# A change to a kernel

A Trainium2 kernel in raw Bass. Each change is traced through the code before it is run; then its result is given, and at the end why.

## The inputs

From the reference program:

~~~python
D_MODEL = 1024
BATCH = 1
SEQ = 1024
DEPTH = 1
N_HEADS_A = 8
N_KV_HEADS_A = 2
HEAD_DIM_A = 64
GROUP_A = N_HEADS_A // N_KV_HEADS_A
N_IDX_HEADS = 4
IDX_DIM = 64
TOPK_MAX = 256
N_HEADS_B = 8
Q_LORA = 384
KV_LORA = 256
NOPE_DIM = 64
ROPE_DIM = 32
V_DIM_B = 64
ROPE_THETA = 10000.0
D_FF = 4 * D_MODEL
PLE_DIM = 256
Q_BLOCK = 128
EPS = 1e-6
IN_SIZES = (
    N_HEADS_A * HEAD_DIM_A,
    N_KV_HEADS_A * HEAD_DIM_A,
    N_KV_HEADS_A * HEAD_DIM_A,
    N_IDX_HEADS * IDX_DIM,
    IDX_DIM,
    N_IDX_HEADS,
    Q_LORA,
    KV_LORA,
    ROPE_DIM,
    D_MODEL,
    D_MODEL,
)
D_IN = sum(IN_SIZES)
kernel_name = "hybrid_dsa_mla_gated_block"
_drawn_inputs = setup_inputs
def setup_inputs(seed: int = 0) -> dict:
    key = jax.random.key(seed)
    ks = jax.random.split(key, 20)
    x = jax.random.normal(ks[0], (BATCH, SEQ, D_MODEL), jnp.float32)
    p = jax.random.normal(ks[1], (DEPTH, BATCH, SEQ, PLE_DIM), jnp.float32)
    offsets = jax.random.randint(ks[2], (BATCH, 1), 0, 4096, dtype=jnp.int32)
    positions = (jnp.arange(SEQ, dtype=jnp.int32)[None, :] + offsets).astype(jnp.int32)
    L = DEPTH
    return {
        "x": x,
        "p": p,
        "positions": positions,
        "g_mix": _gain(ks[3], (L, D_MODEL)),
        "w_in": _dense(ks[4], (L, D_MODEL, D_IN), D_MODEL),
        "g_cq": _gain(ks[5], (L, Q_LORA)),
        "w_uq": _dense(ks[6], (L, Q_LORA, N_HEADS_B * (NOPE_DIM + ROPE_DIM)), Q_LORA),
        "g_ckv": _gain(ks[7], (L, KV_LORA)),
        "w_ukv": _dense(ks[8], (L, KV_LORA, N_HEADS_B * (NOPE_DIM + V_DIM_B)), KV_LORA),
        "w_pa": _dense(ks[9], (L, N_HEADS_A * HEAD_DIM_A, D_MODEL), N_HEADS_A * HEAD_DIM_A),
        "w_pb": _dense(ks[10], (L, N_HEADS_B * V_DIM_B, D_MODEL), N_HEADS_B * V_DIM_B),
        "w_out": _dense(ks[11], (L, D_MODEL, D_MODEL), D_MODEL),
        "g_mlp": _gain(ks[12], (L, D_MODEL)),
        "w_ff1": _dense(ks[13], (L, D_MODEL, D_FF), D_MODEL),
        "w_ff2": _dense(ks[14], (L, D_FF, D_MODEL), D_FF),
        "g_ple": _gain(ks[15], (L, D_MODEL)),
        "w_ple_gate": _dense(ks[16], (L, D_MODEL, D_MODEL), D_MODEL),
        "w_ple": _dense(ks[17], (L, PLE_DIM, D_MODEL), PLE_DIM),
        "g_final": _gain(ks[18], (D_MODEL,)),
    }
def setup_inputs(seed=0):
    import zlib
    import numpy as np
    out = dict(_drawn_inputs(seed))
    spreads = {}
    factors = {'g_cq': 8.0, 'g_ckv': 8.0, 'g_mlp': 3.407, 'g_ple': 8.0, 'g_final': 2.895}
    for name, (base, spread) in spreads.items():
        noise = np.random.default_rng([zlib.crc32(name.encode()), seed]).standard_normal(out[name].shape)
        drawn = base * np.exp(spread * noise) if base else spread * noise
        out[name] = __import__('jax').numpy.asarray(drawn.astype(out[name].dtype))
    for name, factor in factors.items():
        out[name] = (out[name] * factor).astype(out[name].dtype)
    return out
~~~

## The kernel

This version passes the check below. Parts that the changes do not touch are left out, as marked.

~~~python
# ... lines 1 to 3 stand in the diff
P = 128
F32 = mybir.dt.float32
F32R = mybir.dt.float32r
BF16 = mybir.dt.bfloat16
I32 = mybir.dt.int32
ALU = mybir.AluOpType
ACT = mybir.ActivationFunctionType
AXIS = mybir.AxisListType
HEADS, HEAD_DIM = 8, 64
KV_HEADS_A = 2
IDX_HEADS = 4
TOPK = 256
NOPE, ROPE = 64, 32
THETA = 10000.0
EPS = 1e-6
NEG = -1e30
LOWEST = -3e38
SCALE_A = HEAD_DIM ** -0.5
SCALE_B = (NOPE + ROPE) ** -0.5
# ... lines 23 to 27 left out
KT, WCOL = 4, 256
class Place:
    def __init__(self):
        self.slabs = self.groups = self.turns = 0
        self.i, self.per = None, (0, 0, 0)
        self.more = [0, 0]
    def loop(self, i, slabs=0, groups=0, turns=0):
        assert slabs % 2 == 0 and groups % 2 == 0
        self.i, self.per = i, (slabs, groups, turns)
        self.start = (self.slabs, self.groups, self.turns)
    def end(self, trips):
        now = (self.slabs, self.groups, self.turns)
        assert tuple(n - s for n, s in zip(now, self.start)) == self.per, (now, self.start, self.per)
        self.slabs, self.groups, self.turns = (n + p * (trips - 1) for n, p in zip(now, self.per))
        self.i, self.per = None, (0, 0, 0)
# ... lines 43 to 49 left out
    def group(self, slabs=0, turn=False):
        n, per = self.groups, self.per[1]
        self.groups += 1
        self.slabs += slabs
        if turn or not slabs:
            self.turns += 1
            done = ("turn", self.value(self.turns, self.per[2]))
        else:
            done = ("slab", self.value(self.slabs, self.per[0]))
        return n % 2, done, self.value(n // 2, per // 2), self.value(n // 2 + 1, per // 2)
def build(nc, x, p, positions, g_mix, w_in, g_cq, w_uq, g_ckv, w_ukv, w_pa, w_pb, w_out, g_mlp, w_ff1, w_ff2,
          g_ple, w_ple_gate, w_ple, g_final, out):
    _, S, D = x.shape
    FF = w_ff1.shape[2]
    QL, KVL, PL = w_uq.shape[1], w_ukv.shape[1], w_ple.shape[1]
    TT = S // P
    DT = D // P
    QT, KVT = QL // P, KVL // P
    HALF = S // 2
# ... lines 69 to 77 left out
    GATES_N = 2 * D // (2 * WCOL)
    OUT_N = D // (2 * WCOL)
    CHUNK = 4
    FFN = FF // (CHUNK * P)
    KEYS = [(i + 1) * P for i in range(TT)]
    SC_AT = [sum(KEYS[:i]) for i in range(TT)]
    SELECT_FROM = TOPK // P
# ... lines 85 to 87 left out
    gates_d = nc.dram_tensor("gates_scratch", (2 * D // P, P, S), F32, kind="Internal").ap()
    rope_d = nc.dram_tensor("rope_scratch", (2, P, S), F32, kind="Internal").ap()
    ctx = ExitStack()
    with ctx:
        K = 1024
        base = (nc.sbuf_base + 31) // 32 * 32
        def at(name, off, shape, dt=F32):
            return nc.alloc_sbuf_tensor_at(name, [P] + shape, dt, offset=base + off)
        W_AT, NX, R1, R2, T = 0, 24 * K, 88 * K, 136 * K, 182 * K
        MISC = 198 * K
# ... lines 98 to 115 left out
        rms_c = at("rms_c", R1 + 40 * K, [2, S])
# ... lines 117 to 119 left out
        sc = at("sc", R2, [sum(KEYS)])
# ... lines 121 to 132 left out
        rope_a = at("rope_a", T, [S])
        rope_k = at("rope_k", T + 4 * K, [S])
        rope_r = at("rope_r", T + 8 * K, [S])
        rope_cos, rope_sin = at("rope_cos", T + 4 * K, [S]), at("rope_sin", T + 8 * K, [S])
# ... lines 137 to 145 stand in the diff
        inv_f = at("inv_f", NX + 58 * K, [TT, HEADS])
        inv_hl = at("inv_hl", NX + 58 * K + 256, [TT, 2, HEADS], F32R)
        pick = at("pick", NX + 59 * K, [HEADS])
        inv_t = at("inv_t", NX + 60 * K, [S], F32R)
        sig_ab = at("sig_ab", T, [2, 2, S])
        xs = at("xs", T, [2, TT, WCOL])
# ... lines 152 to 165 stand in the diff
        cols = at("cols", small, [COLS])
# ... lines 167 to 173 left out
        eps_c = col("eps")
# ... lines 175 to 180 left out
        shift_c = col("shift", 4)
        neg_pos = col("neg_pos", TT)
        q_norm = col("q_norm", TT)
        kv_norm = col("kv_norm", TT)
# ... lines 185 to 193 left out
        def bank(b, n=1):
            return ps[:, b:b + n, :].rearrange("p b n -> p (b n)")
        def tile_ps(half, j, n=1):
            return bank(4 * half + 2 * j, 2 * n)
        def sem(name):
            return ctx.enter_context(nc.semaphore(name))
        raw_loaded = [sem("raw_loaded0"), sem("raw_loaded1")]
        hi_ready, lo_ready = sem("hi_ready"), sem("lo_ready")
        slab_used, turn_done = sem("slab_used"), sem("turn_done")
        psum_free = [sem("psum_free0"), sem("psum_free1")]
# ... lines 204 to 207 left out
        consts_half = sem("consts_half")
        consts_ready = sem("consts_ready")
# ... lines 210 to 231 left out
        near_masked = sem("near_masked")
        dist_ready = sem("dist_ready")
# ... lines 234 to 239 left out
        c_sum = sem("c_sum")
        gate_ready = sem("gate_ready")
        gate_saved = sem("gate_saved")
# ... lines 243 to 245 left out
        kr_w_loaded = sem("kr_w_loaded")
# ... lines 247 to 253 stand in the diff
        unit_dve = sem("unit_dve")
# ... lines 255 to 266 left out
        m_hi_done = sem("m_hi_done")
# ... lines 268 to 273 stand in the diff
        hid_sq = sem("hid_sq")
        hid_hi_done = sem("hid_hi_done")
        hid_lo_done = sem("hid_lo_done")
# ... lines 277 to 286 left out
        def complete(eng, done):
            eng.wait_ge(turn_done if done[0] == "turn" else slab_used, done[1])
        def freed(eng, half, count):
            if not isinstance(count, int) or count > 0:
                eng.wait_ge(psum_free[half], count)
        def flat(slab):
            return slab[:, :, :].rearrange("q k c -> q (k c)")
# ... lines 294 to 306 stand in the diff
        LATENTS = [(cq[:, k, :], cq_lo[:, k, :], cq_hi[:, k, :], rms_c[:, 0, :], k == 0, max(k - 1, 0), g_cq_c[:, k:k + 1])
                   for k in range(QT)]
        LATENTS += [(ckv[:, k, :], ckv_lo[:, k, :], ckv_hi[:, k, :], rms_c[:, 1, :], k == 0, QT - 1, g_ckv_c[:, k:k + 1])
                    for k in range(KVT)]
        def free_count(g):
            return g // 2 + 1
        PAIRS = HEADS // 2
        ORDER = [(TT - 1 - g, g) for g in reversed(range(TT // 2))]
        STEPS = [(br, i, p) for br in "BA" for big, small in ORDER for p in range(PAIRS) for i in (big, small)]
        N = len(STEPS)
        NB = N // 2
        BANK_BLOCKS = HALF // P
        RING = 3
        S_BANK, PV_BANK = 4, 3
# ... lines 321 to 339 left out
        for half in range(2):
# ... lines 341 to 347 left out
        def turned_after(n, e):
# ... lines 349 to 356 stand in the diff
            engine.wait_ge(unit_act if UNITS[u][0] == "act" else unit_dve, UNITS[u][1])
        def sums_of(br):
            at0 = TT * HEADS * "BA".index(br)
# ... lines 360 to 367 left out
        def _(sp):
            at_ = Place()
            def load(src, nk=KT, n=WCOL):
                s, first, num, _ = at_.slab()
# ... lines 372 to 462 left out
            with sp.Fori(0, FFN) as i:
# ... lines 464 to 466 left out
                for j in range(4):
                    load(f2[bass.ds(i * (CHUNK * P), CHUNK * P), j * WCOL:(j + 1) * WCOL]
                         .rearrange("(k q) c -> q k c", q=P))
                at_.end(FFN)
# ... lines 471 to 477 stand in the diff
                freed(sp, g % 2, free_count(g))
# ... lines 479 to 482 left out
        def _(pool):
            at_ = Place()
            with nc.allow_non_contiguous_dma(reason="gain and position columns, one float per partition"):
# ... lines 486 to 499 stand in the diff
                    s, _, num, _ = at_.slab()
                    pool.wait_ge(hi_ready, num + 1)
                    pool.tensor_tensor(w_lo[s][:, :, :], w_raw[s][:, :, :], w_hi[s][:, :, :].bitcast(F32),
                                       ALU.subtract).then_inc(lo_ready, 1)
            lo_parts(2)
            pool.wait_ge(near_dist, SELECT_FROM)
            for i in range(SELECT_FROM):
                diag = sc[:, SC_AT[i] + i * P:SC_AT[i] + KEYS[i]]
                pool.affine_select(out=diag, in_=diag, compare_op=ALU.is_ge, fill=-NEG, base=0,
                                   pattern=[[-1, P]], channel_multiplier=1).then_inc(near_masked, 1)
            lo_parts(4)
            for i in range(SELECT_FROM, TT):
                diag = sc[:, SC_AT[i] + i * P:SC_AT[i] + KEYS[i]]
                pool.wait_ge(rel_used, IDX_HEADS * (i - SELECT_FROM + 1))
                pool.affine_select(out=diag, in_=diag, compare_op=ALU.is_ge, fill=LOWEST, base=0,
                                   pattern=[[-1, P]], channel_multiplier=1).then_inc(far_masked, 1)
            lo_parts(8)
            def latent_lo(c):
# ... lines 518 to 520 left out
                if not first:
                    pool.wait_ge(c_sq, c + 1)
                    if before >= 1:
                        pool.wait_ge(c_sum, before)
                    pool.tensor_tensor(total, total, stage[:, :], ALU.add).then_inc(c_sum, 1)
# ... lines 526 to 532 left out
            def lo_loop(trips, n):
                with pool.Fori(0, trips) as i:
                    at_.loop(i, n, 0)
# ... lines 536 to 541 stand in the diff
                pool.tensor_tensor(yb_lo[:, k, :], yb[:, k, :], yb_hi[:, k, :].bitcast(F32),
                                   ALU.subtract).then_inc(yb_split, 1)
            pool.wait_ge(norm_ready, 2)
            pool.memset(ones[:, :], 1.0).then_inc(ones_again, 1)
# ... lines 546 to 549 left out
        def _(act):
            at_ = Place()
            ahead = Place()
            steps = [0]
            def link(ins):
                steps[0] += 1
                ins.then_inc(act_step, 1)
                act.wait_ge(act_step, steps[0])
            def hi_parts(k, dmas=1):
                for _ in range(k):
                    s, first, num, filled = ahead.slab(dmas)
                    act.wait_ge(raw_loaded[s], filled)
                    if first >= 2:
                        act.wait_ge(slab_used, num - 1)
                    act.activation(w_hi[s][:, :, :], w_raw[s][:, :, :], ACT.Copy).then_inc(hi_ready, 1)
            def group(slabs=0):
                half, done, _, free = at_.group(slabs)
                complete(act, done)
                return half
# ... lines 569 to 651 left out
            act.activation(va[:, :, :].rearrange("q t n -> q (t n)"), bank(4 * half, 2), ACT.Copy).then_inc(
# ... lines 653 to 659 left out
            hi_parts(2)
# ... lines 661 to 676 stand in the diff
                    complete(act, done)
                    for t in range(2):
                        n = 2 * j + t
# ... lines 680 to 694 stand in the diff
            act.wait_ge(kr_in, 1)
            act.sem_inc(psum_free[half], 1)
            hi_parts(2, QT)
            half = group(1)
            act.activation(qr[:, :, :].rearrange("q u n -> q (u n)"), bank(4 * half, 4), ACT.Copy).then_inc(qr_in, 1)
            act.wait_ge(qr_in, 1)
            act.sem_inc(psum_free[half], 1)
# ... lines 702 to 732 left out
            def take_y(n):
                br, i, p = STEPS[n]
                act.wait_ge(pv_done, n + 1)
                act.activation(y_of(br)[:, p, i * P:(i + 1) * P], bank(PV_BANK)[:, 0:P],
                               ACT.Copy).then_inc(y_copied, 1)
            for n in range(N + 3):
                if n >= 3:
                    take_y(n - 3)
                for e in range(2):
                    if 1 <= n <= N:
                        copy_turned(n - 1, e)
                    if n < N:
# ... lines 745 to 754 stand in the diff
                    copy_inv("B")
                if n == N + 1:
                    copy_inv("A")
                if n in YB_HI_AT:
                    k = YB_HI_AT.index(n)
                    act.wait_ge(y_norm, 2 * YT)
                    act.activation(yb_hi[:, k, :], yb[:, k, :], ACT.Copy).then_inc(yb_hi_done, 1)
            for p in range(PAIRS):
                act.wait_ge(y_norm, 2 * YT + 2 * (p + 1))
                act.activation(ya_hi[:, p, :], ya[:, p, :], ACT.Copy).then_inc(y_hi_done, 1)
# ... lines 765 to 771 left out
            def norm_hi_part(gain, k):
                act.activation(n2_hi[:, bass.ds(k, 1), :].rearrange("q a n -> q (a n)"),
                               h[:, bass.ds(k, 1), :].rearrange("q a n -> q (a n)"), ACT.Copy,
                               scale=gain[:, bass.ds(k, 1)]).then_inc(norm_hi, 1)
            with act.Fori(0, OUT_N) as i:
                at_.loop(i, 4, 2, 2)
                ahead.loop(i, 4)
                for j in range(2):
                    hi_parts(2)
                    half, _, _, free = at_.group(2, turn=True)
                    freed(act, half, free)
                    act.activation(gated[:, :, :], h[:, bass.ds(i * 4 + 2 * j, 2), :], ACT.Square).then_inc(h_sq, 1)
                    for t in range(2):
                        norm_hi_part(g_mlp_c, i * 4 + (2 * j + t))
# ... lines 786 to 822 stand in the diff
                freed(act, half, free)
                for k in (2 * q, 2 * q + 1):
                    if k >= 2:
                        act.wait_ge(sq_ready, SQ3 + k - 1)
# ... lines 827 to 835 stand in the diff
                act.activation(tmp[:, q % 2, :, :], tmp[:, q % 2, :, :], ACT.Sigmoid).then_inc(gate_fn, 1)
# ... lines 837 to 839 left out
            for t in range(TT):
# ... lines 841 to 846 left out
                act.activation(rstd_c[:, t % 2:t % 2 + 1], ss_c[:, t % 2:t % 2 + 1], ACT.Sqrt,
                               bias=eps_c, scale=1.0 / D).then_inc(fin_std, 1)
        @block.vector
        def _(dve):
            at_ = Place()
            steps = [0]
            def link(ins):
                steps[0] += 1
                ins.then_inc(dve_step, 1)
                dve.wait_ge(dve_step, steps[0])
            def group(slabs=0, turn=False):
                half, done, _, free = at_.group(slabs, turn)
                complete(dve, done)
                return half
# ... lines 861 to 903 left out
            for arg, quarter in ((rope_r[lo:hi, :], 0.25), (stage[lo:hi, :], 0.0)):
# ... lines 905 to 908 left out
                link(dve.scalar_tensor_tensor(arg, turns, -TWO_PI_2, arg, ALU.mult, ALU.add))
# ... lines 910 to 916 stand in the diff
            dve.tensor_scalar(w_tok[:, :, :].rearrange("q t h -> q (t h)"), bank(7)[:, 0:TT * IDX_HEADS],
# ... lines 918 to 1020 left out
            def scale_y(br, p):
                dve.wait_ge(y_copied, y_steps(br, p))
                for half in range(2):
                    u = UNIT_AT["spread", br, p, half]
                    dve.wait_ge(turned, u + 1)
# ... lines 1026 to 1029 left out
            for n in range(N + 1):
                for e in range(2):
                    if n == N:
                        break
                    br, i, p = STEPS[n]
# ... lines 1035 to 1052 stand in the diff
                if n >= 1:
                    copy_turned(n - 1)
                if n == NB + 2:
                    dve.wait_ge(pv_done, NB)
# ... lines 1057 to 1087 left out
            dve.memset(sq_sum[:, :], 0.0).then_inc(sq_ready, 1)
            with dve.Fori(0, OUT_N) as i:
                at_.loop(i, 4, 2, 2)
                for j in range(2):
                    half = group(2, turn=True)
                    dve.tensor_copy(h[:, bass.ds(i * 4 + 2 * j, 2), :].rearrange("q a n -> q (a n)"),
                                    bank(4 * half, 4)).then_inc(psum_free[half], 1)
                    dve.wait_ge(h_sq, i * 2 + (j + 1))
                    dve.tensor_tensor(gated[:, 0, :], gated[:, 0, :], gated[:, 1, :], ALU.add).then_inc(sq_pair, 1)
                    dve.wait_ge(sq_pair, i * 2 + (j + 1))
# ... lines 1098 to 1107 stand in the diff
                dve.scalar_tensor_tensor(n2_lo[:, k, :], h[:, k, :], gain[:, k:k + 1],
# ... lines 1109 to 1120 stand in the diff
                    for t in range(2):
                        dve.scalar_tensor_tensor(tmp[:, j, t, :], tile_ps(half, t), 0.0, rms[:, :], ALU.max,
                                                 ALU.mult).then_inc(relu_ready if t == 0 else psum_free[half], 1)
                    for t in range(2):
                        n = 2 * j + t
                        dve.wait_ge(hid_hi_done, i * 4 + (n + 1))
                        dve.tensor_tensor(hid_lo[:, n, :], tmp[:, j, t, :], hid_hi[:, n, :].bitcast(F32),
                                          ALU.subtract).then_inc(hid_lo_done, 1)
# ... lines 1129 to 1139 left out
            for q in range(4):
                add_out(q)
                for k in (2 * q, 2 * q + 1):
                    dve.wait_ge(h_sq, 4 + k + 1)
                    if k >= 1:
                        dve.wait_ge(sq_ready, SQ3 + k)
                        dve.tensor_tensor(sq_sum[:, :], sq_sum[:, :], tmp[:, 1, k % 2, :], ALU.add).then_inc(sq_ready, 1)
                    else:
# ... lines 1148 to 1154 stand in the diff
                    dve.tensor_tensor(tmp[:, q % 2, t, :], tile_ps(half, t), rms[:, :], ALU.mult).then_inc(
                        gate_in if t == 0 else psum_free[half], 1)
# ... lines 1157 to 1160 left out
                dve.tensor_tensor(gate, gate, bank(4 * half, 4), ALU.mult).then_inc(psum_free[half], 1)
# ... lines 1162 to 1164 left out
            for t in range(TT):
                half, _, _, _ = at_.group()
# ... lines 1167 to 1174 left out
        def _(pe):
            at_ = Place()
            def group():
                half, _, before, _ = at_.group()
                freed(pe, half, before)
                return half
            def product(half, tiles, slabs, moving, open_=False, first_wait=None, after=None):
                total = sum(nk for nk in slabs)
                k = 0
                for nk in slabs:
                    s, _, num, _ = at_.slab()
                    pe.wait_ge(lo_ready, num + 1)
                    for kk in range(nk):
                        if first_wait:
                            first_wait(k)
                        xh, xl = moving(k)
                        for j, (c, w) in enumerate(tiles):
                            wh, wl = w_hi[s][:, kk, c:c + w], w_lo[s][:, kk, c:c + w]
                            for wm, xm, a, z in ((wh, xh, True, False), (wh, xl, False, False), (wl, xh, False, True)):
                                for t in range(2):
                                    last = pe.matmul(bank(4 * half + 2 * j + t)[0:w, :], wm,
                                                     xm[:, t * HALF:(t + 1) * HALF],
                                                     start=(k == 0 and a), stop=(k == total - 1 and z and not open_))
                        if after:
                            after(k)
                        k += 1
                    last.then_inc(slab_used, 1)
            FULL = ((0, P), (P, P))
            normed = lambda k: (n_hi[:, k, :], n_lo[:, k, :])
            residual = lambda k: (n2_hi[:, k, :], n2_lo[:, k, :])
# ... lines 1205 to 1211 stand in the diff
                                 start=True, stop=True)
            last.then_inc(col_done, 1)
            for t in range(TT):
# ... lines 1215 to 1219 left out
                last.then_inc(turn_done, 1)
# ... lines 1221 to 1252 left out
            freed(pe, VA_GROUP % 2, (VA_GROUP - 2) // 2 + 1)
            for t in range(TT):
                last = pe.transpose(bank(4 * half, 2)[:, t * P:(t + 1) * P], va_features[:, t * P:(t + 1) * P], ident[:, :])
# ... lines 1256 to 1261 stand in the diff
            for c in range(2):
                for t in range(2):
                    last = pe.matmul(bank(4 * half + 2 * c + t), ones[:, :], rms_c[:, c, t * HALF:(t + 1) * HALF],
                                     start=True, stop=True)
            last.then_inc(turn_done, 1)
            half = group()
            freed(pe, SUM_GROUP % 2, free_count(SUM_GROUP))
            for c in range(2):
                for t in range(TT):
# ... lines 1271 to 1281 stand in the diff
                    for t, o in enumerate(outs):
                        ins = pe.matmul(o, w, xs2[x][:, t * HALF:(t + 1) * HALF], start=first and a, stop=last and z)
# ... lines 1284 to 1292 left out
            for k0 in range(2):
                s, _, num, _ = at_.slab()
# ... lines 1295 to 1334 left out
            for g in range(2):
# ... lines 1336 to 1345 left out
                if g == 0:
                    last.then_inc(turn_done, 1)
# ... lines 1348 to 1352 left out
            def scores_b(n):
                _, i, p = STEPS[n]
                q = slice(i * P, (i + 1) * P)
                chunks = [(c, min(HALF, KEYS[i] - c)) for c in range(0, KEYS[i], HALF)]
                own, other = (qr, qr_other) if p % 2 == 0 else (qr_other, qr)
# ... lines 1358 to 1364 stand in the diff
                for e in range(2):
                    for lower, (c, w) in enumerate(chunks):
# ... lines 1367 to 1391 stand in the diff
            def turn_probs(n):
                for e, half, u in turn_units(n):
                    pe.wait_ge(prob_ready, 2 * n + e + 1)
# ... lines 1395 to 1399 left out
                    last.then_inc(turned, 1)
            def sum_values(n):
                br, i, p = STEPS[n]
# ... lines 1403 to 1446 left out
            for i in range(DT // 2):
# ... lines 1448 to 1456 left out
                product(half, FULL, (KT,), lambda k: (ya_hi[:, k, :], ya_lo[:, k, :]),
                        first_wait=(lambda k: pe.wait_ge(y_split, k + 1)) if i == 0 else None)
            with pe.Fori(0, OUT_N) as i:
                at_.loop(i, 4, 2, 2)
                for j in range(2):
                    half = group()
                    product(half, FULL, (KT, KT), lambda k: (merged_hi[:, k, :], merged_lo[:, k, :]), open_=True,
                            first_wait=lambda k: pe.wait_ge(m_lo_done, k // 2 + 1))
                    pe.wait_ge(xs_loaded[j], i * 16 + 16)
                    for c in range(2):
                        for t in range(TT):
                            last = pe.matmul(bank(4 * half + 2 * c, 2)[:, t * P:(t + 1) * P],
                                             xs[:, j, t, c * P:(c + 1) * P], ident[:, :], start=False,
                                             stop=(t % 4 == 3))
# ... lines 1471 to 1484 stand in the diff
                for t in range(TT):
# ... lines 1486 to 1507 stand in the diff
            for t in range(TT):
                half = group()
                for k in range(DT):
                    last = pe.transpose(bank(4 * half, 2)[:, k * P:(k + 1) * P], h[:, k, t * P:(t + 1) * P], ident[:, :])
                last.then_inc(turn_done, 1)
# ... lines 1513 to 1529 left out
~~~

## The check

Each version is built for the chip and then run in the instruction-level simulator with its race detector on. The run must end, and the outputs must be finite and agree with the reference within bounds. A version can fail by a data race, a semaphore race, a deadlock, NaN or inf, wrong values, a read of memory that it has not written, or a refusal by the build. The simulator fills memory that was never written with NaN and refuses most reads of bytes that still belong to an earlier tile.

## Change 1, to the kernel above

~~~diff
--- before.py
+++ after.py
@@ -1,3 +1,4 @@
+import itertools
 from contextlib import ExitStack
 import concourse.bass as bass
 from concourse import mybir
@@ -137,9 +138,9 @@
         rope_t = at("rope_t", T, [S])
         perm = at("perm", T + 12 * K, [P])
         kr = at("kr", MISC + 4 * K, [S])
-        prob_b = [at(f"prob_b{e}", T + 4 * e * K, [S]) for e in range(2)]
+        prob_b = [at(f"prob_b{j}", T + 4 * j * K, [S]) for j in range(4)]
         prob_a = [at(f"prob_a{j}", NX + 4 * j * K, [S]) for j in range(4)]
-        prob_tb = [at(f"prob_tb{j}", off, [S]) for j, off in enumerate((T + 8 * K, T + 12 * K, R1 + 28 * K, R1))]
+        prob_tb = [at(f"prob_tb{j}", R1 + 4 * j * K, [S]) for j in range(4)]
         prob_ta = [at(f"prob_ta{j}", NX + (32 + 4 * j) * K, [S]) for j in range(4)]
         ya = at("ya", NX + 16 * K, [YT, S])
         spread = at("spread", NX + 56 * K, [YT, 2, HEAD_DIM], F32R)
@@ -152,14 +153,13 @@
         tmp = at("tmp", T, [2, 2, S])
         pos_f = at("pos_f", MISC, [S])
         rms = at("rms", MISC, [S])
+        mask = at("mask", MISC, [S])
         va_features = at("va_features", MISC + 4 * K, [S])
         sq_sum = at("sq_sum", MISC + 4 * K, [S])
         gfin_row = at("gfin_row", MISC + 4 * K, [D])
         m = MISC + 8 * K
         ident = at("ident", m, [P])
         ones = at("ones", m + 512, [P])
-        ident_b = at("ident_b", m + 1024, [P], BF16)
-        causal_b = at("causal_b", m + 1280, [P], BF16)
         small = m + 1536
         COLS = 72
         assert base + small + 4 * (COLS + 14) <= nc.sbuf_usable_end
@@ -247,7 +247,9 @@
         kr_in = sem("kr_in")
         perm_ready = sem("perm_ready")
         qr_copied = sem("qr_copied")
-        s_ready = sem("s_ready")
+        s_ready = [sem("s_ready0"), sem("s_ready1")]
+        mask_half = sem("mask_half")
+        mask_ready = sem("mask_ready")
         shift_ready = sem("shift_ready")
         prob_ready = sem("prob_ready")
         turned = sem("turned")
@@ -268,6 +270,8 @@
         m_lo_done = sem("m_lo_done")
         h_sq = sem("h_sq")
         sq_ready = sem("sq_ready")
+        sq_summed = sem("sq_summed")
+        root_done = sem("root_done")
         norm_hi = sem("norm_hi")
         norm_lo = sem("norm_lo")
         relu_ready = sem("relu_ready")
@@ -294,13 +298,12 @@
         def wt(w, k0, nk, c0, n):
             return w[k0 * P:(k0 + nk) * P, :].rearrange("(k q) c -> q k c", q=P)[:, :, bass.ds(c0, n)]
         VA_GROUP = TT + 6
-        SUM_GROUP = VA_GROUP + 3
+        SUM_GROUP = VA_GROUP + 3 + GATES_N
         NORM_GROUP = SUM_GROUP + 1
-        KR_GROUP = NORM_GROUP + 1 + 2 * GATES_N
+        KR_GROUP = NORM_GROUP + 1 + GATES_N
         LATENT_GROUPS = ["kr", "q_rope", "swap_k", "q_nope", "swap_q", "q_nope", "k_nope", "k_nope", "v", "v"]
         OUT_GROUP = KR_GROUP + len(LATENT_GROUPS) + DT
-        RMS_GROUPS = (OUT_GROUP + 2 * OUT_N, OUT_GROUP + 2 * OUT_N + 2 + 6 * FFN)
-        FIN_GROUP = RMS_GROUPS[1] + 1 + 4 * OUT_N
+        FIN_GROUP = OUT_GROUP + 2 * OUT_N + 1 + 6 * FFN + 4 * OUT_N
         SQ3 = 2 * OUT_N + 1
         IDX_ORDER = list(range(IDX_HEADS))
         SLOPES = [2.0 ** (-8.0 * (hd + 1) / HEADS) for hd in range(HEADS)]
@@ -349,8 +352,12 @@
             return 1 + max(u for e2, _, u in turn_units(n) if e2 == e)
         def tiles_of(i, half):
             return (0, min(BANK_BLOCKS, i + 1)) if half == 0 else (BANK_BLOCKS, i + 1)
+        def pieces_of(n):
+            br, i, _ = STEPS[n]
+            return 1 if br == "A" else -(-KEYS[i] // HALF)
+        S_COUNT = list(itertools.accumulate(pieces_of(n) for n in range(N)))
         def prob_of(n, e):
-            return prob_b[e] if STEPS[n][0] == "B" else prob_a[2 * (n % 2) + e]
+            return (prob_b if STEPS[n][0] == "B" else prob_a)[2 * (n % 2) + e]
         def prob_t_of(n, e):
             return (prob_tb if STEPS[n][0] == "B" else prob_ta)[2 * (n % 2) + e]
         def wait_copies(engine, u):
@@ -471,7 +478,7 @@
             for q in range(2 * OUT_N):
                 load_kn(pg, q * WCOL)
                 load(wt(pw, 0, 2, q * WCOL, WCOL), 2)
-            freed(sp, RMS_GROUPS[1] % 2, free_count(RMS_GROUPS[1]))
+            sp.wait_ge(sq_summed, 2)
             sp.dma_start(gfin_row[:, :], g_final.partition_broadcast(P)).then_inc(gfin_loaded, 16)
             for t in range(TT):
                 g = FIN_GROUP + t
@@ -486,14 +493,10 @@
                 for c, g in ((g_cq_c, g_cq[0]), (g_ckv_c, g_ckv[0]), (g_mlp_c, g_mlp[0]), (g_ple_c, g_ple[0])):
                     pool.dma_start(c, g.rearrange("(k q) -> q k", q=P)).then_inc(const_cols, 16)
                 pool.dma_start(pos_ci[:, :], positions[0].rearrange("(t q) -> q t", q=P)).then_inc(const_cols, 16)
-            for tl in (ident, ident_b, causal_b):
-                pool.memset(tl[:, :], 0.0).then_inc(consts_half, 1)
+            pool.memset(ident[:, :], 0.0).then_inc(consts_half, 1)
             pool.memset(ones[:, :], 1.0).then_inc(consts_ready, 1)
-            pool.wait_ge(consts_half, 3)
-            for tl in (ident, ident_b):
-                pool.affine_select(out=tl[:, :], in_=tl[:, :], compare_op=ALU.not_equal, fill=1.0, base=0,
-                                   pattern=[[-1, P]], channel_multiplier=1).then_inc(consts_ready, 1)
-            pool.affine_select(out=causal_b[:, :], in_=causal_b[:, :], compare_op=ALU.is_ge, fill=NEG, base=0,
+            pool.wait_ge(consts_half, 1)
+            pool.affine_select(out=ident[:, :], in_=ident[:, :], compare_op=ALU.not_equal, fill=1.0, base=0,
                                pattern=[[-1, P]], channel_multiplier=1).then_inc(consts_ready, 1)
             def lo_parts(k):
                 for _ in range(k):
@@ -536,6 +539,11 @@
                     lo_parts(n)
                     at_.end(trips)
             lo_loop(GATES_N, 4)
+            pool.wait_ge(dist_ready, TT - SELECT_FROM)
+            pool.memset(mask[:, :], 0.0).then_inc(mask_half, 1)
+            pool.wait_ge(mask_half, 1)
+            pool.affine_select(out=mask[:, S - P:S], in_=mask[:, S - P:S], compare_op=ALU.is_ge, fill=-NEG, base=0,
+                               pattern=[[-1, P]], channel_multiplier=1).then_inc(mask_ready, 1)
             lo_parts(HEADS + 1)
             for k in range(YT):
                 pool.wait_ge(yb_hi_done, k + 1)
@@ -661,16 +669,7 @@
             half = group(2)
             latent(4, tile_ps(half, 0), half)
             latent_hi(4, half)
-            half = group()
-            act.activation(rms_c[:, 0, :], tile_ps(half, 0), ACT.Sqrt, bias=eps_c, scale=1.0 / QL)
-            act.activation(rms_c[:, 1, :], tile_ps(half, 1), ACT.Sqrt, bias=eps_c, scale=1.0 / KVL).then_inc(
-                psum_free[half], 1)
-            half = group()
-            act.activation(q_norm, tile_ps(half, 0)[:, 0:TT], ACT.Copy, scale=1.0 / SCALE_B)
-            act.activation(kv_norm, tile_ps(half, 0)[:, TT:2 * TT], ACT.Copy).then_inc(psum_free[half], 1)
-            with act.Fori(0, GATES_N) as i:
-                at_.loop(i, 4, 2)
-                ahead.loop(i, 4)
+            def gates(i, done_trips):
                 for j in range(2):
                     hi_parts(2)
                     half, done, _, free = at_.group(2)
@@ -680,15 +679,28 @@
                         gate = act.activation(stage[:, :], tile_ps(half, t), ACT.Sigmoid)
                         if t == 0:
                             gate.then_inc(gate_ready, 1)
-                            act.wait_ge(gate_ready, i * 2 + (j + 1))
+                            act.wait_ge(gate_ready, i * 2 + (2 * done_trips + j + 1))
                         else:
                             gate.then_inc(psum_free[half], 1)
                             freed(act, half, free)
-                        act.dma_start(gates_d[bass.ds(i * 4 + n, 1)].rearrange("a q n -> q (a n)"),
+                        act.dma_start(gates_d[bass.ds(i * 4 + (4 * done_trips + n), 1)].rearrange("a q n -> q (a n)"),
                                       stage[:, :]).then_inc(gate_saved, 16)
-                        act.wait_ge(gate_saved, i * 64 + 16 * (n + 1))
-                at_.end(GATES_N)
-                ahead.end(GATES_N)
+                        act.wait_ge(gate_saved, i * 64 + (64 * done_trips + 16 * (n + 1)))
+            for part in range(2):
+                with act.Fori(0, GATES_N // 2) as i:
+                    at_.loop(i, 4, 2)
+                    ahead.loop(i, 4)
+                    gates(i, part * (GATES_N // 2))
+                    at_.end(GATES_N // 2)
+                    ahead.end(GATES_N // 2)
+                if part == 0:
+                    half = group()
+                    act.activation(rms_c[:, 0, :], tile_ps(half, 0), ACT.Sqrt, bias=eps_c, scale=1.0 / QL)
+                    act.activation(rms_c[:, 1, :], tile_ps(half, 1), ACT.Sqrt, bias=eps_c, scale=1.0 / KVL).then_inc(
+                        psum_free[half], 1)
+                    half = group()
+                    act.activation(q_norm, tile_ps(half, 0)[:, 0:TT], ACT.Copy, scale=1.0 / SCALE_B)
+                    act.activation(kv_norm, tile_ps(half, 0)[:, TT:2 * TT], ACT.Copy).then_inc(psum_free[half], 1)
             hi_parts(1, QT)
             half = group(2)
             act.activation(kr[:, :], tile_ps(half, 0), ACT.Copy).then_inc(kr_in, 1)
@@ -745,10 +757,8 @@
                         br, i, p = STEPS[n]
                         m, hd, w = 2 * n + e, 2 * p + e, KEYS[i]
                         act.wait_ge(shift_ready, m + 1)
-                        if br == "B" and n >= 1:
-                            act.wait_ge(turned, turned_after(n - 1, e))
-                        src = bank(S_BANK + 2 * e, 2)[:, 0:w] if br == "B" else prob_of(n, e)[:, 0:w]
-                        act.activation(prob_of(n, e)[:, 0:w], src, ACT.Exp, bias=shift_c[:, m % 4:m % 4 + 1],
+                        prob = prob_of(n, e)[:, 0:w]
+                        act.activation(prob, prob, ACT.Exp, bias=shift_c[:, m % 4:m % 4 + 1],
                                        scale=q_norm[:, i:i + 1] if br == "B" else SLOPES[hd],
                                        accum_out=sums_of(br)[:, i, hd:hd + 1]).then_inc(prob_ready, 1)
                 if n == INV_B:
@@ -786,37 +796,44 @@
                     act.wait_ge(sq_ready, i * 2 + (j + 2))
                 at_.end(OUT_N)
                 ahead.end(OUT_N)
-            def root():
-                half = group()
-                act.activation(rms[:, :], tile_ps(half, 0), ACT.Sqrt, bias=eps_c,
-                               scale=1.0 / D).then_inc(psum_free[half], 1)
-            root()
+            def root(n):
+                hi_parts(1)
+                act.wait_ge(sq_summed, n)
+                act.activation(rms[:, :], tile_ps((at_.groups + 1) % 2, 0), ACT.Sqrt, bias=eps_c,
+                               scale=1.0 / D).then_inc(root_done, 1)
+                hi_parts(1)
             half = group()
             act.activation(pt_hi[:, :, :].rearrange("q a n -> q (a n)"), bank(4 * half, 4), ACT.Copy).then_inc(
                 pt_hi_done, 1)
-            def hidden(i):
+            def hidden(i, before):
                 for j in range(2):
-                    hi_parts(2)
+                    if before + j:
+                        hi_parts(2)
                     half, _, _, free = at_.group(2)
                     for t in range(2):
                         n = 2 * j + t
                         if t == 0:
-                            act.wait_ge(relu_ready, i * 2 + (j + 1))
+                            act.wait_ge(relu_ready, i * 2 + (2 * before + j + 1))
                         else:
                             freed(act, half, free)
                         act.activation(tmp[:, j, t, :], tmp[:, j, t, :], ACT.Square).then_inc(hid_sq, 1)
-                        act.wait_ge(hid_sq, i * 4 + (n + 1))
+                        act.wait_ge(hid_sq, i * 4 + (4 * before + n + 1))
                         act.activation(hid_hi[:, n, :], tmp[:, j, t, :], ACT.Copy).then_inc(hid_hi_done, 1)
-            with act.Fori(0, FFN - 1) as i:
-                at_.loop(i, 8, 6)
-                ahead.loop(i, 8)
-                hidden(i)
+            def out_weights():
                 for q in range(4):
                     hi_parts(1)
                     at_.group(1)
-                at_.end(FFN - 1)
-                ahead.end(FFN - 1)
-            hidden(FFN - 1)
+            root(1)
+            hidden(0, 0)
+            out_weights()
+            with act.Fori(0, FFN - 2) as i:
+                at_.loop(i, 8, 6)
+                ahead.loop(i, 8)
+                hidden(i, 1)
+                out_weights()
+                at_.end(FFN - 2)
+                ahead.end(FFN - 2)
+            hidden(0, FFN - 1)
             for q in range(4):
                 hi_parts(1)
                 half, _, _, free = at_.group(1)
@@ -827,9 +844,10 @@
                     act.activation(tmp[:, 1, k % 2, :], h[:, k, :], ACT.Square).then_inc(h_sq, 1)
                 for k in (2 * q, 2 * q + 1):
                     norm_hi_part(g_ple_c, k)
-            root()
+            root(2)
             for q in range(2 * OUT_N):
-                hi_parts(2 if q < 3 else 1)
+                if q:
+                    hi_parts(2 if q < 3 else 1)
                 half, _, _, free = at_.group(2)
                 act.wait_ge(gate_in, q + 1)
                 freed(act, half, free)
@@ -910,7 +928,7 @@
                 link(dve.scalar_tensor_tensor(arg, turns, -TWO_PI_3, arg, ALU.mult, ALU.add))
                 link(dve.tensor_scalar(arg, arg, quarter * 2 * 3.141592653589793, PI, ALU.add, ALU.min))
                 dve.tensor_scalar(arg, arg, -PI, None, ALU.max).then_inc(rope_arg, 1)
-            for slabs in [2] * 6 + [0] + [2] * 2 + [0] * 2 + [2] * (2 * GATES_N):
+            for slabs in [2] * 6 + [0] + [2] * 2 + [2] * GATES_N + [0] * 2 + [2] * GATES_N:
                 at_.group(slabs)
             assert at_.groups == KR_GROUP
             dve.wait_ge(wi_done, 1)
@@ -1035,18 +1053,19 @@
                     m, hd, w = 2 * n + e, 2 * p + e, KEYS[i]
                     top, shift = max_c[:, m % 4:m % 4 + 1], shift_c[:, m % 4:m % 4 + 1]
                     s = bank(S_BANK + 2 * e, 2)[:, 0:w]
-                    dve.wait_ge(s_ready, m + 1)
+                    dve.wait_ge(s_ready[e], S_COUNT[n])
+                    if n % NB >= 2:
+                        dve.wait_ge(turned, turned_after(n - 2, e))
+                    if n == 0 and e == 0:
+                        dve.wait_ge(mask_ready, 1)
+                    if n == NB and e == 0:
+                        dve.wait_ge(near_masked, SELECT_FROM)
+                    less = mask[:, S - w:S] if br == "B" else sc[:, SC_AT[i]:SC_AT[i] + w]
+                    link(dve.tensor_tensor_reduce(prob_of(n, e)[:, 0:w], s, less, 1.0, LOWEST, ALU.subtract, ALU.max, top))
                     if br == "B":
-                        link(dve.tensor_reduce(top, s, AXIS.X, ALU.max))
                         dve.tensor_scalar(shift, top, q_norm[:, i:i + 1], -1.0, ALU.mult,
                                           ALU.mult).then_inc(shift_ready, 1)
                     else:
-                        if n >= NB + 2:
-                            dve.wait_ge(turned, turned_after(n - 2, e))
-                        if n == NB and e == 0:
-                            dve.wait_ge(near_masked, SELECT_FROM)
-                        link(dve.tensor_tensor_reduce(prob_of(n, e)[:, 0:w], s, sc[:, SC_AT[i]:SC_AT[i] + w], 1.0,
-                                                      LOWEST, ALU.subtract, ALU.max, top))
                         dve.tensor_scalar(shift, top, -SLOPES[hd], None, ALU.mult).then_inc(shift_ready, 1)
                 if n == N:
                     invert_sums("A")
@@ -1098,10 +1117,8 @@
                     dve.wait_ge(sq_ready, i * 2 + (j + 1))
                     dve.tensor_tensor(sq_sum[:, :], sq_sum[:, :], gated[:, 0, :], ALU.add).then_inc(sq_ready, 1)
                 at_.end(OUT_N)
-            def inverse():
-                at_.group()
-                g = at_.groups - 1
-                freed(dve, g % 2, free_count(g))
+            def inverse(n):
+                dve.wait_ge(root_done, n)
                 link(dve.reciprocal(rms[:, :], rms[:, :]))
             def norm_lo_part(gain, before, k):
                 dve.wait_ge(norm_hi, before + k + 1)
@@ -1109,12 +1126,12 @@
                                          n2_hi[:, k, :].bitcast(F32), ALU.mult, ALU.subtract).then_inc(norm_lo, 1)
             for k in range(DT):
                 norm_lo_part(g_mlp_c, 0, k)
-            inverse()
             half, _, _, _ = at_.group()
             dve.wait_ge(pt_hi_done, 1)
             dve.tensor_tensor(pt_lo[:, :, :].rearrange("q a n -> q (a n)"), bank(4 * half, 4),
                               pt_hi[:, :, :].rearrange("q a n -> q (a n)").bitcast(F32),
                               ALU.subtract).then_inc(psum_free[half], 1)
+            inverse(1)
             def hidden(i):
                 for j in range(2):
                     half = group(2)
@@ -1148,7 +1165,7 @@
                         dve.tensor_copy(sq_sum[:, :], tmp[:, 1, k % 2, :]).then_inc(sq_ready, 1)
                 for k in (2 * q, 2 * q + 1):
                     norm_lo_part(g_ple_c, DT, k)
-            inverse()
+            inverse(2)
             for q in range(2 * OUT_N):
                 half = group(2)
                 for t in range(2):
@@ -1205,7 +1222,7 @@
             def project(tiles=FULL, wait=None, moving=normed):
                 half = group()
                 product(half, tiles, (KT, KT), moving, first_wait=wait)
-            pe.wait_ge(consts_ready, 4)
+            pe.wait_ge(consts_ready, 2)
             pe.wait_ge(row_ready, 2)
             for c in range(2):
                 last = pe.matmul(bank(2)[:, c:c + 1], rows[0:1, c, :], ones[0:1, 0:1],
@@ -1256,6 +1273,13 @@
             last.then_inc(turn_done, 1)
             project()
             project(((0, P),))
+            def gate_projects():
+                with pe.Fori(0, GATES_N // 2) as i:
+                    at_.loop(i, 4, 2, 2)
+                    project()
+                    project()
+                    at_.end(GATES_N // 2)
+            gate_projects()
             half = group()
             pe.wait_ge(c_sum, 3)
             pe.wait_ge(c_sq, QT + KVT)
@@ -1271,11 +1295,7 @@
                     last = pe.matmul(tile_ps(half, 0)[:, c * TT + t:c * TT + t + 1],
                                      rms_c[0:1, c, t * P:(t + 1) * P], ones[0:1, 0:1], start=True, stop=True)
             last.then_inc(turn_done, 1)
-            with pe.Fori(0, GATES_N) as i:
-                at_.loop(i, 4, 2, 2)
-                project()
-                project()
-                at_.end(GATES_N)
+            gate_projects()
             def three(outs, sides, first, last):
                 (wh, wl), xs2 = sides
                 for w, x, a, z in ((wh, 0, True, False), (wh, 1, False, False), (wl, 0, False, True)):
@@ -1358,7 +1378,7 @@
                 for c, w in chunks:
                     for e in range(2):
                         if c == 0 and n >= 1:
-                            pe.wait_ge(prob_ready, 2 * (n - 1) + e + 1)
+                            pe.wait_ge(shift_ready, 2 * (n - 1) + e + 1)
                         r = slice(e * HEAD_DIM, (e + 1) * HEAD_DIM)
                         pe.matmul(bank(S_BANK + 2 * e + c // HALF)[:, 0:w], qn[r, p, q], kn[r, p, c:c + w],
                                   start=True, stop=False)
@@ -1367,25 +1387,20 @@
                         r = slice(lower * HEAD_DIM + e * ROPE, lower * HEAD_DIM + (e + 1) * ROPE)
                         pe.matmul(bank(S_BANK + 2 * e + c // HALF)[:, 0:w],
                                   (other if lower else own)[r, p // 2, q], kr[r, c:c + w],
-                                  start=False, stop=c + w <= i * P)
-                for e in range(2):
-                    pe.matmul(bank(S_BANK + 2 * e, 2)[:, i * P:(i + 1) * P], ident_b[:, :], causal_b[:, :],
-                              start=False, stop=True).then_inc(s_ready, 1)
+                                  start=False, stop=True).then_inc(s_ready[e], 1)
             def scores_a(n):
                 _, i, p = STEPS[n]
                 q = slice(i * P, (i + 1) * P)
-                if n == NB:
-                    pe.wait_ge(prob_ready, 2 * n)
-                else:
-                    pe.wait_ge(shift_ready, 2 * n)
                 for c in range(0, KEYS[i], HALF):
                     w = min(HALF, KEYS[i] - c)
                     for e in range(2):
+                        if c == 0:
+                            pe.wait_ge(shift_ready, 2 * (n - 1) + e + 1)
                         r = slice(e * HEAD_DIM, (e + 1) * HEAD_DIM)
                         last = pe.matmul(bank(S_BANK + 2 * e + c // HALF)[:, 0:w], qa[r, p, q],
                                          ka[r, p // (PAIRS // KV_HEADS_A), c:c + w], start=True, stop=True)
                         if c + w == KEYS[i]:
-                            last.then_inc(s_ready, 1)
+                            last.then_inc(s_ready[e], 1)
             def unit_free(u):
                 if u >= RING:
                     wait_copies(pe, u - RING)
@@ -1471,14 +1486,14 @@
                     last.then_inc(turn_done, 1)
                 at_.end(OUT_N)
             pe.wait_ge(ones_again, 1)
-            def square_sums():
+            def square_sums(n):
+                g = at_.groups
+                freed(pe, g % 2, free_count(g - 2))
+                pe.wait_ge(sq_ready, 2 * OUT_N + 1 if n == 1 else SQ3 + DT)
                 for t in range(2):
-                    last = pe.matmul(bank(4 * half + t), ones[:, :], sq_sum[:, t * HALF:(t + 1) * HALF],
+                    last = pe.matmul(bank(4 * (g % 2) + t), ones[:, :], sq_sum[:, t * HALF:(t + 1) * HALF],
                                      start=True, stop=True)
-                last.then_inc(turn_done, 1)
-            half = group()
-            pe.wait_ge(sq_ready, 2 * OUT_N + 1)
-            square_sums()
+                last.then_inc(sq_summed, 1)
             half = group()
             pe.wait_ge(p_loaded, 16)
             for f in range(2):
@@ -1486,22 +1501,34 @@
                     last = pe.transpose(bank(4 * half + 2 * f, 2)[:, t * P:(t + 1) * P], p_tok[:, t, f * P:(f + 1) * P],
                                         ident[:, :])
             last.then_inc(turn_done, 1)
-            with pe.Fori(0, FFN) as i:
-                at_.loop(i, 8, 6, 6)
-                project(wait=lambda k: pe.wait_ge(norm_lo, k + 1), moving=residual)
+            def first_project(n):
+                half = group()
+                product(half, FULL, (KT, KT), residual,
+                        first_wait=lambda k: pe.wait_ge(norm_lo, DT * (n - 1) + k + 1),
+                        after=lambda k: square_sums(n) if k == DT - 3 else None)
+                pe.wait_ge(root_done, n)
+            def feed_forward(i, before):
+                if before:
+                    project(moving=residual)
+                else:
+                    first_project(1)
                 project(moving=residual)
                 def hid_there(k):
-                    pe.wait_ge(hid_lo_done, i * 4 + (k + 1))
+                    pe.wait_ge(hid_lo_done, i * 4 + (4 * before + k + 1))
                 for q in range(4):
                     half = group()
                     product(half, FULL, (KT,), lambda k: (hid_hi[:, k, :], hid_lo[:, k, :]),
                             first_wait=hid_there if q == 0 else None)
-                at_.end(FFN)
-            half = group()
-            pe.wait_ge(sq_ready, SQ3 + DT)
-            square_sums()
+            feed_forward(0, 0)
+            with pe.Fori(0, FFN - 1) as i:
+                at_.loop(i, 8, 6, 6)
+                feed_forward(i, 1)
+                at_.end(FFN - 1)
             for q in range(2 * OUT_N):
-                project(wait=(lambda k: pe.wait_ge(norm_lo, DT + k + 1)) if q == 0 else None, moving=residual)
+                if q == 0:
+                    first_project(2)
+                else:
+                    project(moving=residual)
                 half = group()
                 product(half, FULL, (2,), lambda k: (pt_hi[:, k, :], pt_lo[:, k, :]))
             pe.wait_ge(h_final, 2 * OUT_N)
~~~

### Trace

1. Hunks in order.
- `prob_b` grows to four slots at T..T+16K; `prob_tb` moves to R1..R1+16K. `mask` is new at MISC (the bytes of `pos_f` and `rms`). `ident_b` and `causal_b` go.
- `s_ready` becomes a pair; `mask_half`, `mask_ready`, `sq_summed`, `root_done` are new.
- Half of the gate groups go before `SUM_GROUP`; `RMS_GROUPS` goes.
- Pool has fewer constants and builds `mask`.
- ACT: split gate loop, exp in place, new `root`, peeled feed-forward.
- DVE: fused subtract and max for B, `inverse(n)`.
- PE: gate split, `scores_b`/`scores_a` waits, `square_sums` inside a product.

2. Constants. Pool increments `consts_half` once and waits for 1. `consts_ready` gets 1 from `ones` and 1 from `ident`, and PE waits for 2. Any other `consts_ready` wait is not printed.

3. Gate split. GATES_N = 2048/512 = 4, so each part has 2 trips and 4 groups. With TT = 8: VA_GROUP 14, SUM_GROUP 21, NORM_GROUP 22, KR_GROUP 27. PE runs 4 gate groups from 17 to 20, then 21 and 22, then 23 to 26. DVE's list holds `[2] * GATES_N + [0] * 2 + [2] * GATES_N`, the same. In ACT part 1, i=0, j=0: `gate_ready` 5, row 8, `gate_saved` 128+16 = 144. Part 0 ends at `gate_ready` 4 and `gate_saved` 128. The last is 8 and 256. Counts agree.

4. Does a gate write `stage` while Pool still reads it for the latent sums? Formerly the SUM group's turn, behind `c_sum` 3, stood between. Now ACT's first gate waits for `slab_used` of its group. PE gave that after `lo_ready` of a gate slab, which by this reading Pool issues in `lo_loop(GATES_N, 4)`, after the latent adds. And each Pool core runs its share in order on its own partitions. The order holds.

5. `mask`. Pool waits for `dist_ready` 6, memsets, waits, and fills 1e30 where p-j < 0 in columns 896..1023. DVE reads `mask[:, S - w:S]`; for w=128 that is exactly the triangle, for w=1024 the diagonal is the last block. s - 1e30 equals the old added NEG in effect. The lines that read `pos_f` and raise `dist_ready` are left out. Pool stands here before the slabs of `lo_parts(HEADS + 1)`; if `dist_ready` needed those it would hang, but no printed line makes it so. `rms` is written much later, behind DVE's square sums.

6. Operands. `tensor_tensor_reduce` takes one PSUM input and one SBUF input and writes SBUF, the form branch A already used; the Trainium skill's PSUM page forbids only two PSUM tensor inputs.

7. `s_ready[e]` counts. For i=7, chunks are 512 and 512, so each e gets two increments; for i=0, one. `S_COUNT` is 2, 3, 5, 6, and so on; branch A adds 1. PE increments both in its own order, so each threshold has one meaning. Every chunk now ends `stop=True`, with the NOPE matmul opening it.

8. PSUM reuse. Scores of step n in banks 4+2e wait for `shift_ready` 2(n-1)+e+1. DVE raised this after `link` saw the reduce finish. ACT no longer reads these banks, so the old `prob_ready` wait is not needed for them. e=0 and e=1 use different banks.

9. `prob_of` reuse. DVE waits `turned_after(n - 2, e)` for n%NB >= 2; slots alternate by n%2, so n and n-2 share one. Steps NB and NB+1 write `prob_a` for the first time. `shift_c[m % 4]` also repeats every two steps: at n=NB, is the exp of NB-2 finished? The old `prob_ready` 2n wait closed this and is gone, as is the turned wait at these two steps. PE's `turn_probs(NB - 2)` waits `prob_ready`, and if PE issues it before `scores_a(NB)`, `s_ready` carries the order; DVE's own `copy_turned(n - 1)` adds a wait on turned units. The driving loop is among the left out lines. The printed ACT loop copies step n-1's turns before exp n, which agrees with turn n-1 following scores n. No fault is shown.

10. Space reuse. T+12K held `perm`, and T+4K and T+8K the rope tables. The first writes there are at n=0 and n=1 after `s_ready`, which follows the PE swaps and roped operands. R1..R1+40K appears to hold the hi and lo latents (5 tiles x 2 x 4K, ending where `rms_c` starts); their PE readers precede scores. The declarations are left out.

11. Square sums, n=1. OUT_N=2, FFN=8; let g0 be the first feed-forward group. At k=5 `at_.groups` is g0+1, so the sums go to the other half, after `freed` for g-2, the `pt` group. DVE frees that after eight `norm_lo` and `pt_hi_done`, neither needing `rms`. ACT reads `(at_.groups + 1) % 2` with groups = g0: the same half. PE then waits `root_done` before writing it as group g0+1.

12. Deadlock? k=5 lies in the second slab, while `root` converts one slab and then waits for `sq_summed`. The kr lines `hi_parts(1, QT)` before `group(2)` and the shortened last `hi_parts(2 if q < 3 else 1)` show that ACT leads by two slabs. So slabs one and two are already converted, `root`'s first `hi_parts(1)` gives slab three, and the one after the Sqrt gives slab four. No cycle.

13. n=2. `square_sums` waits for `sq_ready` 5+8 = 13 and the free of the q=3 group, both from DVE's q=3 trip, whose inputs do not need PE past k=5. `root(2)` and `if q:` keep the slab total. `sp.wait_ge(sq_summed, 2)` protects `gfin_row` over `sq_sum`.

14. Feed-forward counts. ACT: 1 + 6 + 1 trips, thresholds 2 before + j + 1 up to 16; slabs 8 and groups 6 per loop trip. PE: 1 + 7 trips, `hid_lo_done` up to 32. Two groups and two turns vanish from PE, ACT and DVE alike, and FIN_GROUP = OUT_GROUP+4+1+48+8 matches.

15. Weighing. No printed line yields a certain failure. The riskiest access is DVE's write of `shift_c` and `max_c` at step NB, closed by PE order through `turn_probs` and `s_ready[e]`; next is `mask` over `pos_f`, closed by `dist_ready`. The forecast is a pass, with the remaining doubt in the left out lines.

Verdict before the run: it passes the check (chance of passing: 80 in 100).

### Result

The version failed with a data race.

~~~text
RaceCondition: Single-core race (core 0)
WRITE(stage_99) without proper synchronization with prior op READ(stage_99) which is Pool instruction #47, but this WRITE is only synchronized with Pool instructions through #45.
Prior Instruction I-571 :  PL TensorTensor wait:S[c_sum]>=2 out=[dt.float32@rms_c_78_set+1024:[[2048, 128], [1, 1024]]] in=[dt.float32@rms_c_78_set+1024:[[2048, 128], [1, 1024]], dt.float32@stage_99_set:[[1024, 128], [1, 1024]]] op=AluOpType.add  update:S[c_sum]++1
Current Instruction I-995 : ACT Activation wait:S[slab_used]>=R[Activation_tmp_990] out=[dt.float32@stage_99_set:[[1024, 128], [1, 1024]]] in=[dt.float32@ps_set+2048:[[4096, 128], [1, 1024]], 0, 1, 0] func=ActivationFunctionType.Sigmoid  update:S[gate_ready]++1
~~~

## Trying a fix

The message names Pool's I-571, which waits for `c_sum` >= 2, reads `stage` and raises `c_sum` to 3, and ACT's I-995, the t=0 Sigmoid of `gates`, which overwrites `stage` behind a `slab_used` wait. Pool order is known to it only through #45; the read is #47. Formerly the SUM group stood before the gates: PE waited for `c_sum` 3, and ACT waited for that group's turn. The change puts `if part == 0:` after four gate groups, so that edge comes too late. Step 4 took `lo_ready` and `slab_used` as a substitute, but for the first gate group these reach only Pool's `lo_parts(2)` ahead of `latent_lo(4)`. ACT must wait for the read's own increment before its first gate. QT-1 + KVT-1 = 3 adds make 3 the last count, and one wait before both loops serves every gate.

~~~diff
--- before.py
+++ after.py
@@ -687,4 +687,5 @@
                                       stage[:, :]).then_inc(gate_saved, 16)
                         act.wait_ge(gate_saved, i * 64 + (64 * done_trips + 16 * (n + 1)))
+            act.wait_ge(c_sum, 3)
             for part in range(2):
                 with act.Fori(0, GATES_N // 2) as i:
~~~

The third `c_sum` increment belongs to the reported read, so the first Sigmoid now follows it; the last latent square is covered too, since that add waits for its `c_sq`. The old ACT wait for the SUM turn implied the same count at this point of the slab order, so a new deadlock is unlikely. No slab or group count moves. A second fault may be hidden, most likely around `mask`, the step NB slots or the square sums. Chance of passing: 74 in 100.

The patched version passed the check.

The run confirms that the reported race is gone and shows no second one; the patched version was not run on a chip. The wait cures the reported race and keeps the whole change. It also holds the `hi_parts(2)` of the first gate trip, which does not touch `stage`. "ACT must wait" is too strong: by the code, `pe.wait_ge(c_sum, 3)` before the first `gate_projects()` would reach ACT through `slab_used`; that was not run.

## Why change 1 failed

The rule is that a compute instruction that overwrites what a compute instruction of another engine reads needs a wait, its own or one that reaches it through other engines' waits, that takes in the increment of the last read or of a later compute instruction of the reading engine, or one at or behind an explicit drain of that engine. Before the change the SUM group's turn carried it. Here the increment that reached ACT was an earlier one: it came from the `lo_parts(2)` ahead of `latent_lo(4)`, and the message has Pool known only through #45, before the read #47.

On a chip (not run) no wait orders the pair either, so only timing keeps the two apart. The Trainium skill's GPSIMD page says that a core starts instruction N+1 once its share of N is finished, and that completion needs all eight cores. But the finished subtracts behind the first gate are those of the `lo_parts(2)` ahead of `latent_lo(4)`, so they do not imply that the add's reads are over.

The trace in hindsight. Step 4 went wrong. It asked about exactly the right pair and closed it with "Pool issues in `lo_loop(GATES_N, 4)`, after the latent adds" and "each Pool core runs its share in order on its own partitions". The first is a miscount: slabs 16 and 17, which the first gate group uses, come from the `lo_parts(2)` ahead of `latent_lo(4)`, and only the other 14 gate slabs come from the loop. The step never asked which wait consumes the last `c_sum` increment before the first gate.

The subtracts that the first gate group waits for are issued before the last add, so no wait on the chain that the step relied on takes in the third `c_sum` increment.

The recounted numbers in step 3 hold: `gate_ready` reaches 8 and `gate_saved` 256. Step 9 errs in a detail: it says that a `turned` wait at steps NB and NB+1 is gone, but the old code had none there, since branch A's stood under `if n >= NB + 2` and ACT's under `if br == "B" and n >= 1`. Step 15 then ranked the `shift_c` reuse and `mask` as riskiest and left `stage` out; the patched version keeps both of those unchanged.

To carry over. When work is moved ahead of a group whose wait on a Pool semaphore had protected a shared staging tile, check that a wait on the increment of that read, or of a later Pool compute instruction, still reaches the new writer; an earlier Pool instruction's increment does not cover the read.
